# A change to a kernel

A Trainium2 kernel in Tile for eight cores. Each change is traced through the code before it is run; then its result is given, and at the end why.

## The inputs

From the reference program:

~~~python
D_MODEL = 1024
BATCH = 1
SEQ = 1024
DEPTH = 1
CHUNK = 64
N_MEM = 256
MEM_HEADS = 4
MEM_HEAD_DIM = D_MODEL // MEM_HEADS
MIX_WIDTH = D_MODEL
HG_WIDTH = MIX_WIDTH // 2
HG_HEADS = 4
HG_HEAD_DIM = HG_WIDTH // HG_HEADS
SB_WIDTH = MIX_WIDTH - HG_WIDTH
SB_HEADS = 8
SB_HEAD_DIM = SB_WIDTH // SB_HEADS
SB_BLOCK = 128
D_FF = 2816
IN_COLS = 4 * HG_WIDTH + 3 * SB_WIDTH
EPS = 1e-6
kernel_name = "hybrid_hgrn2_stickbreaking_macaron_layer"
_drawn_inputs = setup_float32
def setup_float32(seed: int = 0) -> dict:
    key = jax.random.key(0)
    ks = jax.random.split(key, 24)
    f32 = jnp.float32
    def w(k, shape, fan_in, gain=1.0):
        return (jax.random.normal(k, shape, f32) * (gain * fan_in ** -0.5)).astype(f32)
    def norm_gain(k, shape):
        return (1.0 + 0.02 * jax.random.normal(k, shape, f32)).astype(f32)
    return {
        "x": jax.random.normal(ks[0], (BATCH, SEQ, D_MODEL), f32),
        "mem": jax.random.normal(ks[1], (BATCH, N_MEM, D_MODEL), f32),
        "ffn1_norm": norm_gain(ks[2], (DEPTH, D_MODEL)),
        "ffn1_w_gu": w(ks[3], (DEPTH, D_MODEL, 2 * D_FF), D_MODEL),
        "ffn1_w_down": w(ks[4], (DEPTH, D_FF, D_MODEL), D_FF),
        "mix_norm": norm_gain(ks[5], (DEPTH, D_MODEL)),
        "w_in": w(ks[6], (DEPTH, D_MODEL, IN_COLS), D_MODEL),
        "hg_lb_raw": (0.5 * jax.random.normal(ks[7], (DEPTH + 1, HG_WIDTH), f32)).astype(f32),
        "hg_gnorm": norm_gain(ks[8], (DEPTH, HG_WIDTH)),
        "sb_gnorm": norm_gain(ks[9], (DEPTH, SB_WIDTH)),
        "w_out": w(ks[10], (DEPTH, MIX_WIDTH, D_MODEL), MIX_WIDTH),
        "mem_q_norm": norm_gain(ks[11], (DEPTH, D_MODEL)),
        "mem_kv_norm": norm_gain(ks[12], (DEPTH, D_MODEL)),
        "mem_w_q": w(ks[13], (DEPTH, D_MODEL, D_MODEL), D_MODEL),
        "mem_w_kv": w(ks[14], (DEPTH, D_MODEL, 2 * D_MODEL), D_MODEL),
        "mem_w_o": w(ks[15], (DEPTH, D_MODEL, D_MODEL), D_MODEL),
        "ffn2_norm": norm_gain(ks[16], (DEPTH, D_MODEL)),
        "ffn2_w_gu": w(ks[17], (DEPTH, D_MODEL, 2 * D_FF), D_MODEL),
        "ffn2_w_down": w(ks[18], (DEPTH, D_FF, D_MODEL), D_FF),
        "final_norm": norm_gain(ks[19], (D_MODEL,)),
    }
def setup_float32(seed=0):
    import zlib
    import numpy as np
    out = dict(_drawn_inputs(seed))
    spreads = {}
    factors = {'ffn1_norm': 5.357,
     'mix_norm': 2.816,
     'hg_gnorm': 8.0,
     'sb_gnorm': 14.311,
     'mem_q_norm': 8.0,
     'mem_kv_norm': 8.0,
     'ffn2_norm': 8.0,
     'final_norm': 8.052}
    for name, (base, spread) in spreads.items():
        noise = np.random.default_rng([zlib.crc32(name.encode()), seed]).standard_normal(out[name].shape)
        drawn = base * np.exp(spread * noise) if base else spread * noise
        out[name] = __import__('jax').numpy.asarray(drawn.astype(out[name].dtype))
    for name, factor in factors.items():
        out[name] = (out[name] * factor).astype(out[name].dtype)
    return out
def setup_inputs():
    return {k: jnp.asarray(v).astype(jnp.bfloat16) for k, v in setup_float32(0).items()}
~~~

## The kernel

This version passes the check below. Parts that the changes do not touch are left out, as marked.

~~~python
from concourse import mybir
import concourse.bass as bass
from concourse.masks import make_identity
BF = mybir.dt.bfloat16
F32 = mybir.dt.float32
H = mybir.dt.float16
A = mybir.ActivationFunctionType
ALU = mybir.AluOpType
AX = mybir.AxisListType
ET = mybir.EngineType
ALL = [list(range(8))]
EPS = 1e-6
RC = 63488
R2 = RC + 15872
R3 = R2 + 49152
E0 = 33792
# ... lines 17 to 19 left out
def kernel(tc, ins, outs):
    nc = tc.nc
    with (
        tc.sbuf_pool(name="P", bufs=1) as P,
        tc.sbuf_pool(name="R", bufs=1) as R,
# ... lines 25 to 31 stand in the diff
    V, S, G, T = nc.vector, nc.scalar, nc.gpsimd, nc.tensor
    pid = nc.sync.partition_id()
    flight = []
    def rt(shape, dt, off, name):
        return R.tile(shape, dt, name=name, offset=off)
    def mm():
        return PSM.tile([128, 512], F32, name="mm")
    def acc():
        return PSA.tile([128, 512], F32, name="acc")
    def trp(dt=H):
        return PST.tile([128, 8, 128], dt, name="tr")
    def load(o, i):
        ins_ = nc.sync.dma_start(out=o, in_=i)
        if len(flight) >= IN_FLIGHT:
            tc.add_manual_dep(ins_.ins, flight[-IN_FLIGHT].ins.name,
# ... lines 47 to 50 left out
    def copy(eng, o, i):
        if eng is S:
            S.activation(o, i, A.Copy)
        else:
            eng.tensor_copy(o, i)
    def bc(ap, n):
        return ap.unsqueeze(2).to_broadcast([ap.shape[0], ap.shape[1], n])
    def mid_bc(ap, n, m):
        return ap.unsqueeze(1).to_broadcast([ap.shape[0], n, m])
    def bcast(cc, dst, src, sem, kind="rearrange", pattern="R p S f -> S p R f"):
        cc.remote_dma_broadcast_einops(dst[:], src[:], remote_sem=sem, **{kind: pattern})
    r1 = rt([128, 8, 256], H, RC, "r1")
    r2 = rt([128, 8, 96], H, RC + 4096, "r2")
    qT = rt([64, 8, 128], H, RC + 5632, "qT")
    kT = rt([64, 8, 128], H, RC + 7680, "kT")
    vr = rt([128, 8, 64], H, RC + 9728, "vr")
    fr = rt([128, 8, 128], H, RC + 10752, "fr")
    qr = rt([128, 8, 128], H, RC + 12800, "qr")
    ir = rt([128, 8, 64], H, RC + 14848, "ir")
# ... lines 70 to 76 stand in the diff
    wg1h = wg1[:].bitcast(H)
    wgv = ins["ffn1_w_gu"][0].rearrange("(k p) (two c) -> p k two c", p=128, two=2)
# ... lines 79 to 84 stand in the diff
            load(wg1[:, ks, 256 * two:256 * two + 256], wgv[:, ks, two, bass.ds(pid * 256, 256)])
    for t in range(1, 8):
        load(xs[t][:], x3[t])
    for two in range(2):
# ... lines 89 to 94 stand in the diff
    V.tensor_copy(ident_h[:], ident[:])
    onesf = P.tile([128, 128], F32, name="onesf")
    V.memset(onesf[:], 1.0)
# ... lines 98 to 101 left out
    def pow_rstd(dst):
        V.tensor_scalar(dst, dst, 1.0 / 1024, EPS, op0=ALU.mult, op1=ALU.add)
        G.tensor_tensor(dst, dst, mhalf[:, 0:dst.shape[1]], op=ALU.pow)
    vps = trp(BF)
    T.transpose(vps[:, 0, 0:8], vrow[0:8, :], ident[0:8, 0:8])
# ... lines 107 to 123 stand in the diff
            xt = rt([128, 8, 128], BF, 16384 + 2048 * t, f"xT{t}")
            ps = trp(BF)
            for k in range(8):
                T.transpose(ps[:, k, :], xs[t][:, k * 128:(k + 1) * 128], ident[:])
            copy(V, xt[:], ps[:])
            xT.append(xt)
        def gate_up(t, a, c0, w):
            ps = mm()
            for k in range(8):
                T.matmul(ps[:, 0:2 * w], xT[t][:, k, :], wg1h[:, k, c0:c0 + 2 * w], start=(k == 0), stop=(k == 7))
            so = (t % 2) * 256
            S.activation(sil[:, so:so + w], ps[:, 0:w], A.Silu, scale=ss1[:, t:t + 1])
# ... lines 136 to 180 stand in the diff
        mT = rt([128, 8, 256], H, 53760, "mT")
        wd1 = []
        wdv = ins["ffn1_w_down"][0].rearrange("(n two p) c -> n p two c", p=128, two=2)
        for n in range(11):
            w = rt([128, 2, 1024], BF, R2 + 4096 * n, f"wd1_{n}")
# ... lines 186 to 188 left out
            if n == 1:
# ... lines 190 to 192 left out
                wkvv = ins["mem_w_kv"][0].rearrange("(k p) (two c) -> p k two c", p=128, two=2)
                for two in range(2):
                    load(wkv[:, :, two, :], wkvv[:, :, two, bass.ds(pid * 128, 128)])
            if n == 8:
                xown = P.tile([128, 1024], BF, name="xr0")
# ... lines 198 to 220 stand in the diff
            T.matmul(ps[:, 0:256], wkv[:, k, 0, :], mT[:, k, :], start=(k == 0), stop=(k == 7))
        S.activation(kvs[:, 0:256], ps[:, 0:256], A.Copy)
        for n in range(2):
            ps = mm()
# ... lines 225 to 230 stand in the diff
        r2f = r2[:].rearrange("p r f -> p (r f)")
        def transposes(dst, src, c0, n, eng):
            ps = trp()
# ... lines 234 to 256 stand in the diff
                pow_rstd(dst)
# ... lines 258 to 304 stand in the diff
                V.tensor_tensor(d4[:, :, hh, :], psv[p0], mid_bc(rbf[p0], 4, 128), op=ALU.mult)
        def proj_N(n, dst):
            ps = mm()
# ... lines 308 to 318 stand in the diff
        V.tensor_tensor(lbw[:, 0:1], vt[:, 44:45], vt[:, 45:46], op=ALU.subtract)
        V.tensor_scalar(lbw[:, 1:2], lbw[:, 0:1], 40.0, -40.0, op0=ALU.min, op1=ALU.max)
        e = rt([128, 1024], F32, 18432, "e")
        L1 = rt([128, 1024], F32, 22528, "L1")
        L2 = rt([128, 1024], F32, 26624, "L2")
        B = rt([128, 1024], F32, 30720, "B")
        S.activation(lbw[:, 2:3], lbw[:, 1:2], A.Exp)
        S.activation(lbw[:, 3:4], lbw[:, 2:3], A.Ln, bias=1.0)
        V.tensor_tensor(lbw[:, 4:5], lbw[:, 1:2], lbw[:, 3:4], op=ALU.subtract)
        S.activation(lbw[:, 5:6], lbw[:, 4:5], A.Exp)
        frf = fr[:].rearrange("p r t -> p (r t)")
        qrf = qr[:].rearrange("p r t -> p (r t)")
        V.tensor_scalar(frf, frf, -1.0, 44.0, op0=ALU.mult, op1=ALU.min)
# ... lines 332 to 373 stand in the diff
        load(ghg[:], ins["hg_gnorm"][0].partition_broadcast(128))
        wout = rt([128, 8, 1024], BF, R2, "wout")
        wmq = rt([128, 8, 1024], BF, R2 + 16384, "wmq")
        wmo = rt([128, 8, 1024], BF, R2 + 32768, "wmo")
        for w, n in ((wout, "w_out"), (wmq, "mem_w_q"), (wmo, "mem_w_o")):
# ... lines 379 to 383 left out
        def load_wg2(b):
            w = rt([128, 2, 8, 352], BF, R3 + 11264 * b if b < 5 else 11264 * (b - 5), f"wg2_{b}")
            for two in range(2):
                for kh in range(2):
                    load(w[:, two, 4 * kh:4 * kh + 4, :], wg2v[:, 4 * kh:4 * kh + 4, two, b, :])
# ... lines 389 to 395 stand in the diff
        off.append(off[-1])
        sp = rt([128, 4608], H, 0, "sp")
        sw = rt([128, 4608], H, 9216, "sw")
        qTn = rt([64, 1024], H, 32768, "qTn")
        qTf = qT[:].rearrange("p r t -> p (r t)")
        S.preload_act_table_set("softplus")
        pieces = []
# ... lines 403 to 409 left out
        for j, c, w in pieces:
            ps = mm()
            o = off[j] + c
            T.matmul(ps[:, 0:w], kT[:, j, :], qTf[:, j * 128 + c:j * 128 + c + w], start=True, stop=(c > 0),
                     skip_group_check=True)
            if c == 0:
                T.matmul(ps[:, 0:128], ident[:], mneg[:], start=False, stop=True, skip_group_check=True)
            S.activation(sp[:, o:o + w], ps[:, 0:w], A.Softplus, scale=0.125)
            lo = max(c, 128)
            if lo < c + w:
                V.tensor_tensor(sp[:, off[j] + lo:o + w], sp[:, off[j] + lo:o + w],
# ... lines 421 to 455 stand in the diff
            for cc_ in range(4):
                c = 4 * g + cc_
                for i in range(4):
                    n = 32 * (i + 1)
                    T.matmul(psv[0:n, cc_, 32 * i:32 * i + 32],
# ... lines 461 to 478 stand in the diff
                     skip_group_check=True)
            if c == 0:
                T.matmul(ps[:, 0:128], ident[:], mpos[:], start=False, stop=False, skip_group_check=True)
            lo = max(c, 128)
            if lo < c + w:
                T.matmul(ps[:, lo - c:w], mstr[:], sp[:, off[j + 1] + lo - 128:off[j + 1] + c + w - 128],
# ... lines 485 to 497 stand in the diff
    for b in range(5, 8):
# ... lines 499 to 512 stand in the diff
    hst = P.tile([128, 12], F32, name="hst")
    def head_norm(src, nh, hd, c0, dst):
        f = src[:].rearrange("p r v -> p (r v)")
        V.tensor_tensor(sqh[:], f, f, op=ALU.mult)
        st = hst[:, c0:c0 + nh]
        V.tensor_reduce(st, sqh[:].rearrange("p (h d) -> p h d", h=nh), AX.X, ALU.add)
        S.activation(st, st, A.Ln, scale=1.0 / hd, bias=epst[:])
# ... lines 520 to 562 stand in the diff
            for dc in range(2):
                r_ = (2 * g + hh) * 2 + dc
                T.matmul(psv[:, hh, :], q2T[:, r_, :], kva[:, r_, 0:256], start=(dc == 0), stop=(dc == 1))
        mx = mst[:, 2 * g:2 * g + 2]
        V.tensor_reduce(mx, psv, AX.X, ALU.max)
        V.tensor_scalar(mx, mx, rs3[:], -1.0, op0=ALU.mult, op1=ALU.mult)
        for hh in range(2):
# ... lines 570 to 585 stand in the diff
            r_ = 4 * g + r4
            for n in range(2):
# ... lines 588 to 639 stand in the diff
~~~

## The check

Each version is built for the chip and then run in the instruction-level simulator with its race detector on. The run must end, and the outputs must be finite and agree with the reference within bounds. A version can fail by a data race, a semaphore race, a deadlock, NaN or inf, wrong values, a read of memory that it has not written, or a refusal by the build. The simulator fills memory that was never written with NaN and refuses most reads of bytes that still belong to an earlier tile. Tile gives a tile its slot at its first write; tiles of one tag take their slots in the order in which the code first writes them, while other ready work may be reordered; a deadlock over slots is found when the kernel is built.

## Change 1, to the kernel above

~~~diff
--- before.py
+++ after.py
@@ -25,7 +25,7 @@
         tc.psum_pool(name="PSA", bufs=2) as PSA,
         tc.psum_pool(name="PSM", bufs=4) as PSM,
         tc.psum_pool(name="PST", bufs=2) as PST,
-        tc.manual_schedule(engines={ET.Pool, ET.SP, ET.Activation}),
+        tc.manual_schedule(engines={ET.Pool, ET.SP, ET.Activation, ET.DVE, ET.PE}),
     ):
         body(tc, nc, ins, outs[0], P, R, PSA, PSM, PST)
 def body(tc, nc, ins, out, P, R, PSA, PSM, PST):
@@ -70,7 +70,6 @@
     kva = P.tile([128, 8, 512], H, name="kva")
     osr = P.tile([128, 8, 64], H, name="osr")
     ohr = P.tile([128, 8, 64], H, name="ohr")
-    S.preload_act_table_set("silu_and_others")
     x3 = ins["x"][0].rearrange("(t p) c -> t p c", p=128)
     xs = [rt([128, 1024], BF, 2048 * t, f"x{t}") for t in range(8)]
     wg1 = rt([128, 8, 704], BF, 32768, "wg1")
@@ -79,6 +78,11 @@
     vrow = P.tile([46, 128], BF, name="vrow")
     load(xs[0][:], x3[0])
     S.dma_start(out=vrow[0:8, :], in_=ins["ffn1_norm"][0].rearrange("(k p) -> k p", p=128))
+    S.preload_act_table_set("silu_and_others")
+    for i, n in enumerate(("mix_norm", "mem_q_norm", "mem_kv_norm", "ffn2_norm")):
+        S.dma_start(out=vrow[8 * i + 8:8 * i + 16, :], in_=ins[n][0].rearrange("(k p) -> k p", p=128))
+    S.dma_start(out=vrow[40:44, :], in_=ins["sb_gnorm"][0].rearrange("(k p) -> k p", p=128))
+    S.dma_start(out=vrow[44:46, :], in_=ins["hg_lb_raw"][:, :])
     for kh in range(2):
         ks = slice(4 * kh, 4 * kh + 4)
         for two in range(2):
@@ -89,6 +93,13 @@
         load(wg1[:, :, 512 + 96 * two:608 + 96 * two], wgv[:, :, two, bass.ds(pid * 96 + 2048, 96)])
     zer = P.tile([128, 128], BF, name="zer")
     V.memset(zer[:], 0.0)
+    warm = P.tile([128, 512], BF, name="hT")
+    V.memset(warm[:], 0.0)
+    def keep_warm(n):
+        ps = acc()
+        for _ in range(n):
+            T.matmul(ps[:], zer[:], warm[:], start=True, stop=True)
+    keep_warm(10)
     ident = P.tile([128, 128], BF, name="ident")
     make_identity(nc, ident[:])
     ident_h = P.tile([128, 128], H, name="ident_h")
@@ -107,17 +118,15 @@
     vt0 = P.tile([128, 8], F32, name="vt0")
     V.tensor_copy(vt0[:], vps[:, 0, 0:8])
     cc1 = tc.collective(replica_groups=ALL,
-                        shared_outs=[t[:] for t in (r1, r2, kva, fr, qT, kT, vr, qr, ir, ohr, osr)], sems=8)
+                        shared_outs=[t[:] for t in (r1, r2, kva, fr, qT, kT, vr, qr, ir, ohr, osr)], sems=9)
     with cc1 as cc:
-        s_r1, s_r2, s_kv, s_f, s_sb, s_qi, s_oh, s_os = cc.sems
+        s_r1, s_r2, s_kv, s_f, s_sb, s_q, s_iv, s_oh, s_os = cc.sems
         ss1 = P.tile([128, 8], F32, name="ss1")
         sqj = P.tile([128, 1024], BF, name="sqj")
         a1 = rt([128, 8, 256], H, 44032, "a1")
         a2 = rt([128, 8, 96], H, 48128, "a2")
         sil = P.tile([128, 512], H, name="sil")
         xT = []
-        for k in range(8):
-            V.tensor_scalar(wg1h[:, k, 0:512], wg1[:, k, 0:512], vt0[:, k:k + 1], None, op0=ALU.mult)
         def prep(t):
             S.activation(sqj[:], xs[t][:], A.Square, accum_out=ss1[:, t:t + 1])
             pow_rstd(ss1[:, t:t + 1])
@@ -136,45 +145,11 @@
             V.scalar_tensor_tensor(a[:, t, :], ps[:, w:2 * w], ss1[:, t:t + 1], sil[:, so:so + w],
                                    op0=ALU.mult, op1=ALU.mult)
         prep(0)
+        for k in range(4):
+            V.tensor_scalar(wg1h[:, k, 0:512], wg1[:, k, 0:512], vt0[:, k:k + 1], None, op0=ALU.mult)
         prep(1)
-        for t in range(8):
-            if t + 2 < 8:
-                prep(t + 2)
-            gate_up(t, a1, 0, 256)
-        bcast(cc, r1, a1, s_r1)
-        for i, n in enumerate(("mix_norm", "mem_q_norm", "mem_kv_norm", "ffn2_norm")):
-            S.dma_start(out=vrow[8 * i + 8:8 * i + 16, :], in_=ins[n][0].rearrange("(k p) -> k p", p=128))
-        S.dma_start(out=vrow[40:44, :], in_=ins["sb_gnorm"][0].rearrange("(k p) -> k p", p=128))
-        S.dma_start(out=vrow[44:46, :], in_=ins["hg_lb_raw"][:, :])
-        for k in range(8):
-            V.tensor_scalar(wg1h[:, k, 512:704], wg1[:, k, 512:704], vt0[:, k:k + 1], None, op0=ALU.mult)
-        for t in range(8):
-            gate_up(t, a2, 512, 96)
-        bcast(cc, r2, a2, s_r2)
-        trii = P.tile([128, 128], H, name="trii")
-        G.memset(trii[:], 1.0)
-        G.affine_select(out=trii[:], in_=trii[:], compare_op=ALU.is_ge, fill=0.0, base=0,
-                        pattern=[[-1, 128]], channel_multiplier=1)
-        mstr = P.tile([128, 128], H, name="mstr")
-        G.memset(mstr[:], 1.0)
-        G.affine_select(out=mstr[:], in_=mstr[:], compare_op=ALU.is_gt, fill=0.0, base=0,
-                        pattern=[[1, 128]], channel_multiplier=-1)
-        mincl = P.tile([128, 128], H, name="mincl")
-        G.memset(mincl[:], 1.0)
-        G.affine_select(out=mincl[:], in_=mincl[:], compare_op=ALU.is_ge, fill=0.0, base=0,
-                        pattern=[[1, 128]], channel_multiplier=-1)
-        mneg = P.tile([128, 128], BF, name="mneg")
-        G.memset(mneg[:], 0.0)
-        G.affine_select(out=mneg[:], in_=mneg[:], compare_op=ALU.is_gt, fill=-1e6, base=0,
-                        pattern=[[1, 128]], channel_multiplier=-1)
-        mpos = P.tile([128, 128], BF, name="mpos")
-        G.memset(mpos[:], 0.0)
-        G.affine_select(out=mpos[:], in_=mpos[:], compare_op=ALU.is_gt, fill=1e6, base=0,
-                        pattern=[[1, 128]], channel_multiplier=-1)
-        vps = trp(BF)
-        T.transpose(vps[:, 0, 0:46], vrow[:, :], ident[0:46, 0:46])
-        vt = P.tile([128, 46], F32, name="vt")
-        V.tensor_copy(vt[:], vps[:, 0, 0:46])
+        for k in range(4, 8):
+            V.tensor_scalar(wg1h[:, k, 0:512], wg1[:, k, 0:512], vt0[:, k:k + 1], None, op0=ALU.mult)
         wkv = rt([128, 8, 2, 128], BF, R3 + 49152, "wkv")
         mem = rt([128, 2, 1024], BF, 49664, "mem")
         memh = mem[:].bitcast(H)
@@ -198,23 +173,60 @@
                 load(xown[:], ins["x"][0][bass.ds(pid * 128, 128), :])
         winv = ins["w_in"][0].rearrange("(k p) c -> p k c", p=128)
         wg_in = {}
-        for i, (n, c0) in enumerate((("f", 512), ("sq", 2048), ("sk", 2560), ("sv", 3072), ("q", 0), ("i", 1024), ("g", 1536))):
+        for i, (n, c0) in enumerate((("f", 512), ("sq", 2048), ("sk", 2560), ("q", 0), ("i", 1024), ("sv", 3072), ("g", 1536))):
             w = rt([128, 8, 512], BF, R3 + 8192 * i, f"win_{n}")
             for half in range(4):
                 ks = slice(2 * half, 2 * half + 2)
                 load(w[:, ks, :], winv[:, ks, c0:c0 + 512])
             wg_in[n] = w
         ssm = P.tile([128, 2], F32, name="ssm")
-        for t in range(2):
-            S.activation(sqj[:], mem[:, t, :], A.Square, accum_out=ssm[:, t:t + 1])
-        S.preload_act_table_set("natural_log_exp_and_others")
-        pow_rstd(ssm[:])
-        for t in range(2):
+        for t in range(8):
+            if t + 2 < 8:
+                prep(t + 2)
+            gate_up(t, a1, 0, 256)
+            if t == 4:
+                trii = P.tile([128, 128], H, name="trii")
+                G.memset(trii[:], 1.0)
+                G.affine_select(out=trii[:], in_=trii[:], compare_op=ALU.is_ge, fill=0.0, base=0,
+                                pattern=[[-1, 128]], channel_multiplier=1)
+                mstr = P.tile([128, 128], H, name="mstr")
+                G.memset(mstr[:], 1.0)
+                G.affine_select(out=mstr[:], in_=mstr[:], compare_op=ALU.is_gt, fill=0.0, base=0,
+                                pattern=[[1, 128]], channel_multiplier=-1)
+                mincl = P.tile([128, 128], H, name="mincl")
+                G.memset(mincl[:], 1.0)
+                G.affine_select(out=mincl[:], in_=mincl[:], compare_op=ALU.is_ge, fill=0.0, base=0,
+                                pattern=[[1, 128]], channel_multiplier=-1)
+                mneg = P.tile([128, 128], BF, name="mneg")
+                G.memset(mneg[:], 0.0)
+                G.affine_select(out=mneg[:], in_=mneg[:], compare_op=ALU.is_gt, fill=-1e6, base=0,
+                                pattern=[[1, 128]], channel_multiplier=-1)
+                mpos = P.tile([128, 128], BF, name="mpos")
+                G.memset(mpos[:], 0.0)
+                G.affine_select(out=mpos[:], in_=mpos[:], compare_op=ALU.is_gt, fill=1e6, base=0,
+                                pattern=[[1, 128]], channel_multiplier=-1)
+                vps = trp(BF)
+                T.transpose(vps[:, 0, 0:46], vrow[:, :], ident[0:46, 0:46])
+                vt = P.tile([128, 46], F32, name="vt")
+                V.tensor_copy(vt[:], vps[:, 0, 0:46])
+            if t == 5:
+                for k in range(8):
+                    V.tensor_scalar(wg1h[:, k, 512:704], wg1[:, k, 512:704], vt0[:, k:k + 1], None, op0=ALU.mult)
+            if t == 6:
+                for m in range(2):
+                    S.activation(sqj[:], mem[:, m, :], A.Square, accum_out=ssm[:, m:m + 1])
+                pow_rstd(ssm[:])
+        bcast(cc, r1, a1, s_r1)
+        def mem_T(t):
             V.tensor_scalar(memh[:, t, :], mem[:, t, :], ssm[:, t:t + 1], None, op0=ALU.mult)
             ps = trp()
             for k in range(8):
                 T.transpose(ps[:, k, :], memh[:, t, k * 128:(k + 1) * 128], ident_h[:])
             V.tensor_tensor(mT[:, :, t * 128:(t + 1) * 128], ps[:], bc(vt[:, 24:32], 128), op=ALU.mult)
+        for t in range(3):
+            gate_up(t, a2, 512, 96)
+            if t < 2:
+                mem_T(t)
         kvs = P.tile([128, 512], H, name="kvs")
         ps = mm()
         for k in range(8):
@@ -225,6 +237,10 @@
             for k in range(8):
                 T.matmul(ps[:, 0:128], mT[:, k, n * 128:(n + 1) * 128], wkv[:, k, 1, :], start=(k == 0), stop=(k == 7))
             S.activation(kvs[:, 256 + n * 128:384 + n * 128], ps[:, 0:128], A.Copy)
+        for t in range(3, 8):
+            gate_up(t, a2, 512, 96)
+        S.preload_act_table_set("natural_log_exp_and_others")
+        bcast(cc, r2, a2, s_r2)
         bcast(cc, kva, kvs, s_kv, "repeat", "R p f -> S p R f")
         aT = rt([128, 22, 128], H, 57856, "aT")
         r1f = r1[:].rearrange("p r f -> p (r f)")
@@ -234,23 +250,25 @@
             for c in range(n):
                 T.transpose(ps[:, c, :], src[:, c * 128:(c + 1) * 128], ident_h[:])
             copy(eng, dst[:, c0:c0 + n, :], ps[:, 0:n, :])
+        y0, y1 = acc(), acc()
+        def down(y, h, lo, hi):
+            for c in range(lo, hi):
+                T.matmul(y[:], aT[:, c, :], wd1[c // 2][:, c % 2, h * 512:(h + 1) * 512],
+                         start=(c == 0), stop=(c == 21))
         cc.wait_inc(s_r1, 16, acquire=[r1[:]])
         transposes(aT, r1f[:, 0:1024], 0, 8, V)
         transposes(aT, r1f[:, 1024:2048], 8, 8, S)
+        for h, y in ((0, y0), (1, y1)):
+            down(y, h, 0, 16)
         cc.wait_inc(s_r2, 16, acquire=[r2[:]])
         transposes(aT, r2f[:, :], 16, 6, V)
-        y0, y1 = acc(), acc()
-        for lo, hi in ((0, 16), (16, 22)):
-            for h, y in ((0, y0), (1, y1)):
-                for c in range(lo, hi):
-                    T.matmul(y[:], aT[:, c, :], wd1[c // 2][:, c % 2, h * 512:(h + 1) * 512],
-                             start=(c == 0), stop=(c == 21))
+        for h, y in ((0, y0), (1, y1)):
+            down(y, h, 16, 22)
         ssr = P.tile([128, 16], F32, name="ssr")
-        def finish_residual(y0, y1, scale, xin, xout, col):
-            for h, y in ((0, y0), (1, y1)):
-                sl = slice(h * 512, (h + 1) * 512)
-                V.scalar_tensor_tensor(xout[:, sl], y[:], scale, xin[:, sl], op0=ALU.mult, op1=ALU.add)
-                S.activation(sqj[:, sl], xout[:, sl], A.Square, accum_out=ssr[:, col + h:col + h + 1])
+        def residual(h, y, scale, xin, xout, col):
+            sl = slice(h * 512, (h + 1) * 512)
+            V.scalar_tensor_tensor(xout[:, sl], y[:], scale, xin[:, sl], op0=ALU.mult, op1=ALU.add)
+            S.activation(sqj[:, sl], xout[:, sl], A.Square, accum_out=ssr[:, col + h:col + h + 1])
         def rstd_of(dst, col, pool):
             V.tensor_tensor(dst, ssr[:, col:col + 1], ssr[:, col + 1:col + 2], op=ALU.add)
             if pool:
@@ -258,47 +276,46 @@
             else:
                 S.activation(dst, dst, A.Ln, scale=1.0 / 1024, bias=epst[:])
                 S.activation(dst, dst, A.Exp, scale=-0.5)
-        def normT(xb, g0):
+        def residual_T(y0, y1, scale, xin, xout, col, g0):
             hT = P.tile([128, 8, 128], H, name="hT")
-            for h in range(2):
+            for h, y in ((0, y0), (1, y1)):
+                residual(h, y, scale, xin, xout, col)
                 ps = trp()
                 for c in range(4):
-                    T.transpose(ps[:, c, :], xb[:, (4 * h + c) * 128:(4 * h + c + 1) * 128], ident_h[:])
+                    T.transpose(ps[:, c, :], xout[:, (4 * h + c) * 128:(4 * h + c + 1) * 128], ident_h[:])
                 V.tensor_tensor(hT[:, 4 * h:4 * h + 4, :], ps[:, 0:4, :],
                                 bc(vt[:, g0 + 4 * h:g0 + 4 * h + 4], 128), op=ALU.mult)
             return hT
+        def col_proj(w, c0, hT, after=None):
+            ps = mm()
+            psv = ps[:].rearrange("p (h t) -> p h t", h=4)
+            for c in range(4):
+                for k in range(4):
+                    T.matmul(psv[:, c, :], w[:, k, c0 + c * 128:c0 + (c + 1) * 128], hT[:, k, :],
+                             start=(k == 0), stop=False, skip_group_check=True)
+            for c in range(4):
+                for k in range(4, 8):
+                    T.matmul(psv[:, c, :], w[:, k, c0 + c * 128:c0 + (c + 1) * 128], hT[:, k, :],
+                             start=False, stop=(k == 7), skip_group_check=True)
+            return psv
         x1 = P.tile([128, 1024], H, name="xr1")
-        finish_residual(y0, y1, 0.5, xown, x1, 0)
-        h2T = normT(x1, 8)
+        h2T = residual_T(y0, y1, 0.5, xown, x1, 0, 8)
         rs2 = P.tile([128, 1], F32, name="rs2")
         rstd_of(rs2[:], 0, True)
         dg = P.tile([128, 128], F32, name="dg")
         V.tensor_scalar(dg[:], ident[:], rs2[:], None, op0=ALU.mult)
-        rbp = mm()
-        T.matmul(rbp[:, 0:128], onesf[:], dg[:], start=True, stop=True)
         rbf = P.tile([128, 128], F32, name="rbf")
-        S.activation(rbf[:], rbp[:, 0:128], A.Copy)
         sqs = rt([64, 8, 128], H, 34816, "sqs")
         sks = rt([64, 8, 128], H, 36864, "sks")
         vs = rt([128, 8, 64], H, 38912, "vs")
         fs = rt([128, 8, 128], H, 39936, "fs")
         qs = rt([128, 8, 128], H, 41984, "qs")
         is_ = rt([128, 8, 64], H, 44032, "is")
-        def proj_T(n):
-            ps = mm()
-            psv = ps[:].rearrange("p (h t) -> p h t", h=4)
-            for c in range(4):
-                for k in range(8):
-                    T.matmul(psv[:, c, :], wg_in[n][:, k, c * 128:(c + 1) * 128], h2T[:, k, :],
-                             start=(k == 0), stop=(k == 7))
-            return psv
-        def proj_hg(n, dst):
-            psv = proj_T(n)
+        def proj_hg(psv, dst):
             for d in range(2):
                 V.tensor_tensor(dst[:].rearrange("p (h d) t -> p h d t", d=2)[:, :, d, :], psv,
                                 mid_bc(rbf[:], 4, 128), op=ALU.mult)
-        def proj_sb(n, dst):
-            psv = proj_T(n)
+        def proj_sb(psv, dst):
             d4 = dst[:].rearrange("d (c h) t -> d c h t", h=2)
             for hh in range(2):
                 p0 = slice(64 * hh, 64 * hh + 64)
@@ -308,11 +325,15 @@
             for k in range(8):
                 T.matmul(ps[:], h2T[:, k, :], wg_in[n][:, k, :], start=(k == 0), stop=(k == 7))
             S.activation(dst, ps[:], A.Copy, scale=rs2[:])
-        proj_hg("f", fs)
+        pf = col_proj(wg_in["f"], 0, h2T)
+        rbp = mm()
+        T.matmul(rbp[:, 0:128], onesf[:], dg[:], start=True, stop=True)
+        S.activation(rbf[:], rbp[:, 0:128], A.Copy)
+        proj_hg(pf, fs)
         bcast(cc, fr, fs, s_f)
-        proj_sb("sq", sqs)
+        proj_sb(col_proj(wg_in["sq"], 0, h2T), sqs)
         bcast(cc, qT, sqs, s_sb)
-        proj_sb("sk", sks)
+        proj_sb(col_proj(wg_in["sk"], 0, h2T), sks)
         bcast(cc, kT, sks, s_sb)
         cc.wait_inc(s_f, 16, acquire=[fr[:]])
         lbw = P.tile([128, 8], F32, name="lbw")
@@ -332,42 +353,14 @@
         S.activation(e[:], frf, A.Exp)
         S.activation(L1[:], e[:], A.Ln, bias=1.0)
         S.activation(L2[:], e[:], A.Ln, scale=lbw[:, 5:6], bias=1.0)
+        Lk = rt([128, 1024], F32, 53248, "Lk")
+        V.scalar_tensor_tensor(Lk[:], frf, lbw[:, 3:4], L1[:], op0=ALU.subtract, op1=ALU.subtract)
+        proj_hg(col_proj(wg_in["q"], 0, h2T), qs)
+        bcast(cc, qr, qs, s_q)
+        proj_N("i", is_[:].rearrange("p s f -> p (s f)"))
+        bcast(cc, ir, is_, s_iv)
         proj_N("sv", vs[:].rearrange("p s f -> p (s f)"))
-        bcast(cc, vr, vs, s_sb)
-        proj_hg("q", qs)
-        bcast(cc, qr, qs, s_qi)
-        proj_N("i", is_[:].rearrange("p s f -> p (s f)"))
-        bcast(cc, ir, is_, s_qi)
-        V.tensor_tensor_scan(B[:], L2[:], L1[:], 0.0, op0=ALU.add, op1=ALU.subtract)
-        V.scalar_tensor_tensor(L1[:], frf, lbw[:, 3:4], L1[:], op0=ALU.subtract, op1=ALU.subtract)
-        Bs = B[:].rearrange("p (n t) -> p n t", t=32)
-        B4 = B[:].rearrange("p (c i t) -> p c i t", c=8, i=4)
-        mids = B4[:, :, :, 15]
-        D = rt([128, 1024], F32, 26624, "D")
-        Eq = rt([128, 1024], BF, 45056, "Eq")
-        Kb = rt([128, 8, 4, 32], BF, 47104, "Kb")
-        Qm = rt([128, 1024], BF, 49152, "Qm")
-        Qi = rt([128, 8, 4, 32], BF, 51200, "Qi")
-        V.tensor_tensor(D[:].rearrange("p (n t) -> p n t", t=32), Bs, Bs[:, :, 15:16].to_broadcast([128, 32, 32]),
-                        op=ALU.subtract)
-        S.activation(Eq[:], D[:], A.Exp)
-        ww = P.tile([128, 8, 4, 4], F32, name="ww")
-        wwh = P.tile([128, 8, 4, 4], BF, name="wwh")
-        fsc = P.tile([128, 7, 4], F32, name="fsc")
-        fsh = P.tile([128, 7, 4], BF, name="fsh")
-        dcy = P.tile([128, 8], F32, name="dcy")
-        V.tensor_tensor(ww[:], mids.unsqueeze(3).to_broadcast([128, 8, 4, 4]),
-                        mids.unsqueeze(2).to_broadcast([128, 8, 4, 4]), op=ALU.subtract)
-        V.tensor_scalar(ww[:], ww[:], 0.0, None, op0=ALU.min)
-        S.activation(wwh[:], ww[:], A.Exp)
-        V.tensor_tensor(fsc[:], B4[:, 1:8, :, 15], B4[:, 0:7, 3, 15:16].to_broadcast([128, 7, 4]), op=ALU.subtract)
-        S.activation(fsh[:], fsc[:], A.Exp)
-        V.memset(dcy[:, 0:1], 0.0)
-        S.activation(dcy[:, 1:8], fsc[:, :, 3], A.Exp)
-        V.tensor_tensor(L1[:], L1[:], D[:], op=ALU.subtract)
-        S.activation(Kb[:].rearrange("p c i t -> p (c i t)"), L1[:], A.Exp)
-        dcb = rt([128, 64, 8], F32, 20480, "dcb")
-        G.tensor_copy(dcb[:], mid_bc(dcy[:], 64, 8))
+        bcast(cc, vr, vs, s_iv)
         gx = rt([128, 512], H, 57856, "gx")
         proj_N("g", gx[:])
         ghg = rt([128, 512], BF, 58880, "ghg")
@@ -389,7 +382,29 @@
             wg2.append(w)
         for b in range(5):
             load_wg2(b)
-        cc.wait_inc(s_sb, 48, acquire=[qT[:], kT[:], vr[:]])
+        V.tensor_tensor_scan(B[:], L2[:], L1[:], 0.0, op0=ALU.add, op1=ALU.subtract)
+        Bs = B[:].rearrange("p (n t) -> p n t", t=32)
+        B4 = B[:].rearrange("p (c i t) -> p c i t", c=8, i=4)
+        mids = B4[:, :, :, 15]
+        D = rt([128, 1024], F32, 26624, "D")
+        Eq = rt([128, 1024], BF, 45056, "Eq")
+        Kb = rt([128, 8, 4, 32], BF, 47104, "Kb")
+        Qm = rt([128, 1024], BF, 49152, "Qm")
+        Qi = rt([128, 8, 4, 32], BF, 51200, "Qi")
+        V.tensor_tensor(D[:].rearrange("p (n t) -> p n t", t=32), Bs, Bs[:, :, 15:16].to_broadcast([128, 32, 32]),
+                        op=ALU.subtract)
+        V.tensor_tensor(Lk[:], Lk[:], D[:], op=ALU.subtract)
+        ww = P.tile([128, 8, 4, 4], F32, name="ww")
+        wwh = P.tile([128, 8, 4, 4], BF, name="wwh")
+        fsc = P.tile([128, 7, 4], F32, name="fsc")
+        fsh = P.tile([128, 7, 4], BF, name="fsh")
+        dcy = P.tile([128, 8], F32, name="dcy")
+        V.tensor_tensor(ww[:], mids.unsqueeze(3).to_broadcast([128, 8, 4, 4]),
+                        mids.unsqueeze(2).to_broadcast([128, 8, 4, 4]), op=ALU.subtract)
+        V.tensor_scalar(ww[:], ww[:], 0.0, None, op0=ALU.min)
+        V.tensor_tensor(fsc[:], B4[:, 1:8, :, 15], B4[:, 0:7, 3, 15:16].to_broadcast([128, 7, 4]), op=ALU.subtract)
+        V.memset(dcy[:, 0:1], 0.0)
+        cc.wait_inc(s_sb, 32, acquire=[qT[:], kT[:]])
         off = [0]
         for j in range(8):
             off.append(off[-1] + (8 - j) * 128)
@@ -421,35 +436,46 @@
                                 sp[:, off[j + 1] + lo - 128:off[j + 1] + c + w - 128], op=ALU.add)
         V.tensor_scalar(qTn[:], qTf, -0.125, None, op0=ALU.mult)
         S.preload_act_table_set("natural_log_exp_and_others")
-        cc.wait_inc(s_qi, 32, acquire=[qr[:], ir[:]])
-        V.tensor_tensor(Qm[:], qrf, Eq[:], op=ALU.mult)
+        S.activation(wwh[:], ww[:], A.Exp)
+        S.activation(Kb[:].rearrange("p c i t -> p (c i t)"), Lk[:], A.Exp)
+        S.activation(Eq[:], D[:], A.Exp)
+        S.activation(fsh[:], fsc[:], A.Exp)
+        S.activation(dcy[:, 1:8], fsc[:, :, 3], A.Exp)
         Qm4 = Qm[:].rearrange("p (c i t) -> p c i t", c=8, i=4)
-        Ki = [None]
-        ko = 53248
-        for i in (3, 1, 2):
+        Ki = [Kb, None, None, None]
+        for i, ko, eng in ((3, 53248, V), (1, 55296, G), (2, 56320, G)):
             ki = rt([128, 8, i + 1, 32], BF, ko, f"ki{i}")
-            ko += 512 * (i + 1)
-            V.tensor_tensor(ki[:], Kb[:, :, 0:i + 1, :], wwh[:, :, i, 0:i + 1].unsqueeze(3).to_broadcast([128, 8, i + 1, 32]),
-                            op=ALU.mult)
-            Ki.append(ki)
-        Ki = [Kb, Ki[2], Ki[3], Ki[1]]
+            eng.tensor_tensor(ki[:], Kb[:, :, 0:i + 1, :],
+                              wwh[:, :, i, 0:i + 1].unsqueeze(3).to_broadcast([128, 8, i + 1, 32]), op=ALU.mult)
+            Ki[i] = ki
+        dcb = rt([128, 64, 8], F32, 20480, "dcb")
+        G.tensor_copy(dcb[:], mid_bc(dcy[:], 64, 8))
         KdN = rt([128, 8, 128], BF, 18432, "KdN")
-        ps = trp(BF)
-        for c in range(8):
-            T.transpose(ps[:, c, :], Ki[3][:, c, :, :].rearrange("p i t -> p (i t)"), ident[:])
-        V.tensor_copy(KdN[:], ps[:])
-        V.tensor_tensor(Qi[:, 1:8, :, :].rearrange("p c i t -> p (c i) t"),
-                        Qm4[:, 1:8, :, :].rearrange("p c i t -> p (c i) t"),
-                        bc(fsh[:].rearrange("p c i -> p (c i)"), 32), op=ALU.mult)
-        kvp = mm()
-        kvp3 = kvp[:].rearrange("p (v c) -> p v c", c=8)
-        for c in range(8):
-            T.matmul(kvp3[:, :, c], KdN[:, c, :], ir[:, c, :], start=True, stop=True, skip_group_check=True)
         Sal = rt([128, 64, 8], BF, 22528, "Sal")
-        V.tensor_tensor_scan(Sal[:].rearrange("p v c -> p (v c)"), dcb[:].rearrange("p v c -> p (v c)"),
-                             kvp[:], 0.0, op0=ALU.mult, op1=ALU.add)
         At = rt([128, 8, 128], H, 23552, "At")
-        for g in range(2):
+        oss = rt([128, 8, 64], H, 30720, "oss")
+        ohs = rt([128, 8, 64], H, 31744, "ohs")
+        op_ = acc()
+        opv = op_[:].rearrange("p (c v) -> p c v", c=8)
+        def hg_state():
+            ps = trp(BF)
+            for c in range(8):
+                T.transpose(ps[:, c, :], Ki[3][:, c, :, :].rearrange("p i t -> p (i t)"), ident[:])
+            cc.wait_inc(s_q, 16, acquire=[qr[:]])
+            V.tensor_tensor(Qm[:], qrf, Eq[:], op=ALU.mult)
+            V.tensor_copy(KdN[:], ps[:])
+            V.tensor_tensor(Qi[:, 1:8, :, :].rearrange("p c i t -> p (c i) t"),
+                            Qm4[:, 1:8, :, :].rearrange("p c i t -> p (c i) t"),
+                            bc(fsh[:].rearrange("p c i -> p (c i)"), 32), op=ALU.mult)
+        def hg_kv():
+            cc.wait_inc(s_iv, 32, acquire=[ir[:], vr[:]])
+            kvp = mm()
+            kvp3 = kvp[:].rearrange("p (v c) -> p v c", c=8)
+            for c in range(8):
+                T.matmul(kvp3[:, :, c], KdN[:, c, :], ir[:, c, :], start=True, stop=True, skip_group_check=True)
+            V.tensor_tensor_scan(Sal[:].rearrange("p v c -> p (v c)"), dcb[:].rearrange("p v c -> p (v c)"),
+                                 kvp[:], 0.0, op0=ALU.mult, op1=ALU.add)
+        def hg_att(g):
             ps = mm()
             psv = ps[:].rearrange("p (c t) -> p c t", c=4)
             T.matmul(ps[:], zer[:], Qm[:, 0:512], start=True, stop=False, skip_group_check=True)
@@ -461,18 +487,16 @@
                              Ki[i][:, c, 0:i + 1, :].rearrange("p i t -> p (i t)"), Qm4[:, c, i, :],
                              start=False, stop=(cc_ == 3 and i == 3), skip_group_check=True)
             V.tensor_tensor(At[:, 4 * g:4 * g + 4, :], psv, mid_bc(mincl[:], 4, 128), op=ALU.mult)
-        op_ = acc()
-        opv = op_[:].rearrange("p (c v) -> p c v", c=8)
-        for c in range(8):
-            T.matmul(opv[:, c, :], At[:, c, :], ir[:, c, :], start=True, stop=(c == 0))
-            if c:
-                T.matmul(opv[:, c, :], Qi[:, c, :, :].rearrange("p i t -> p (i t)"), Sal[:, :, c - 1],
-                         start=False, stop=True)
-        oss = rt([128, 8, 64], H, 30720, "oss")
-        ohs = rt([128, 8, 64], H, 31744, "ohs")
-        V.tensor_copy(ohs[:].rearrange("p c v -> p (c v)"), op_[:])
-        bcast(cc, ohr, ohs, s_oh)
-        for j, c, w in pieces:
+        def hg_out():
+            for c in range(8):
+                T.matmul(opv[:, c, :], At[:, c, :], ir[:, c, :], start=True, stop=(c == 0))
+                if c:
+                    T.matmul(opv[:, c, :], Qi[:, c, :, :].rearrange("p i t -> p (i t)"), Sal[:, :, c - 1],
+                             start=False, stop=True)
+            V.tensor_copy(ohs[:].rearrange("p c v -> p (c v)"), op_[:])
+            bcast(cc, ohr, ohs, s_oh)
+        ops = acc()
+        def sb_weights(j, c, w):
             ps = mm()
             o = off[j] + c
             T.matmul(ps[:, 0:w], kT[:, j, :], qTn[:, j * 128 + c:j * 128 + c + w], start=True, stop=False,
@@ -485,13 +509,28 @@
                          start=False, stop=False, skip_group_check=True)
             T.matmul(ps[:, 0:w], trii[:], sp[:, o:o + w], start=False, stop=True, skip_group_check=True)
             S.activation(sw[:, o:o + w], ps[:, 0:w], A.Exp, scale=-1.0)
-        ops = acc()
-        for i in range(8):
-            for j in range(i + 1):
+        def sb_values(j):
+            for i in range(j, 8):
                 o = off[j] + (i - j) * 128
-                T.matmul(ops[:, i * 64:(i + 1) * 64], sw[:, o:o + 128], vr[:, j, :], start=(j == 0), stop=(j == i))
+                T.matmul(ops[:, i * 64:(i + 1) * 64], sw[:, o:o + 128], vr[:, j, :], start=(j == i), stop=(j == 0),
+                         skip_group_check=True)
+        hg_steps = {3: hg_state, 5: hg_kv, 6: lambda: hg_att(0), 7: lambda: hg_att(1), 9: hg_out}
+        for n, (j, c, w) in enumerate(pieces):
+            sb_weights(j, c, w)
+            if n in hg_steps:
+                hg_steps[n]()
+        for j in reversed(range(8)):
+            sb_values(j)
         V.tensor_copy(oss[:].rearrange("p c v -> p (c v)"), ops[:])
         bcast(cc, osr, oss, s_os)
+        ge = rt([128, 512], F32, 59904, "ge")
+        gs = rt([128, 512], H, 61952, "gs")
+        V.tensor_scalar(ge[:], gx[:], -1.0, 44.0, op0=ALU.mult, op1=ALU.min)
+        S.activation(ge[:], ge[:], A.Exp)
+        S.activation(ge[:], ge[:], A.Ln, bias=1.0)
+        S.activation(gs[:], ge[:], A.Exp, scale=-1.0)
+        V.tensor_tensor(gx[:], gx[:], ghg[:], op=ALU.mult)
+        V.tensor_tensor(gx[:], gx[:], gs[:], op=ALU.mult)
         cc.wait_inc(s_kv, 16, acquire=[kva[:]])
         cc.wait_inc(s_oh, 16, acquire=[ohr[:]])
         cc.wait_inc(s_os, 16, acquire=[osr[:]])
@@ -499,14 +538,6 @@
         load_wg2(b)
     wd2 = []
     wdv2 = ins["ffn2_w_down"][0].rearrange("(n two p) c -> n p two c", p=128, two=2)
-    ge = rt([128, 512], F32, 59904, "ge")
-    V.tensor_scalar(ge[:], gx[:], -1.0, 44.0, op0=ALU.mult, op1=ALU.min)
-    S.activation(ge[:], ge[:], A.Exp)
-    S.activation(ge[:], ge[:], A.Ln, bias=1.0)
-    gs = rt([128, 512], H, 61952, "gs")
-    S.activation(gs[:], ge[:], A.Exp, scale=-1.0)
-    V.tensor_tensor(gx[:], gx[:], ghg[:], op=ALU.mult)
-    V.tensor_tensor(gx[:], gx[:], gs[:], op=ALU.mult)
     sqh = rt([128, 512], BF, E0 + 0, "sqh")
     on = rt([128, 1024], H, E0 + 2048, "on")
     oT = rt([128, 8, 128], H, E0 + 4096, "oT")
@@ -520,43 +551,36 @@
         S.activation(st, st, A.Exp, scale=-0.5)
         V.tensor_tensor(dst.rearrange("p (h d) -> p h d", h=nh), f.rearrange("p (h d) -> p h d", h=nh),
                         bc(st, hd), op=ALU.mult)
+    y0, y1 = acc(), acc()
+    def w_out(lo, hi):
+        for h, y in ((0, y0), (1, y1)):
+            for c in range(lo, hi):
+                T.matmul(y[:], oT[:, c, :], wout[:, c, h * 512:(h + 1) * 512], start=(c == 0), stop=(c == 7))
     head_norm(ohr, 4, 128, 8, on[:, 0:512])
     V.tensor_tensor(on[:, 0:512], on[:, 0:512], gx[:], op=ALU.mult)
     ps = trp()
     for c in range(4):
         T.transpose(ps[:, c, :], on[:, c * 128:(c + 1) * 128], ident_h[:])
     V.tensor_copy(oT[:, 0:4, :], ps[:, 0:4, :])
+    w_out(0, 4)
     head_norm(osr, 8, 64, 0, on[:, 512:1024])
     ps = trp()
     for c in range(4):
         T.transpose(ps[:, c, :], on[:, 512 + c * 128:640 + c * 128], ident_h[:])
     V.tensor_tensor(oT[:, 4:8, :], ps[:, 0:4, :], bc(vt[:, 40:44], 128), op=ALU.mult)
-    y0 = acc()
-    y1 = acc()
-    order = [0, 1, 2, 3, 4, 5, 6, 7]
-    for lo in (0, 4):
-        for h, y in ((0, y0), (1, y1)):
-            for n in range(lo, lo + 4):
-                c = order[n]
-                T.matmul(y[:], oT[:, c, :], wout[:, c, h * 512:(h + 1) * 512], start=(n == 0), stop=(n == 7))
+    w_out(4, 8)
     x2 = P.tile([128, 1024], H, name="xr0")
-    finish_residual(y0, y1, 1.0, x1, x2, 2)
-    h3T = normT(x2, 16)
+    h3T = residual_T(y0, y1, 1.0, x1, x2, 2, 16)
     rs3 = P.tile([128, 1], F32, name="rs3")
     rstd_of(rs3[:], 2, False)
     V.tensor_scalar(rs3[:], rs3[:], 0.0625, None, op0=ALU.mult)
     q2T = rt([128, 8, 128], H, E0 + 6144, "q2T")
-    for g in range(2):
-        ps = mm()
-        psv = ps[:].rearrange("p (h t) -> p h t", h=4)
-        for c in range(4):
-            for k in range(8):
-                T.matmul(psv[:, c, :], wmq[:, k, (4 * g + c) * 128:(4 * g + c + 1) * 128], h3T[:, k, :],
-                         start=(k == 0), stop=(k == 7))
-        copy(S if g else V, q2T[:, 4 * g:4 * g + 4, :], psv)
     pr = rt([128, 4, 256], H, E0 + 8192, "pr")
     mst = P.tile([128, 12], F32, name="mst")
-    for g in range(2):
+    pT = rt([128, 8, 128], H, E0 + 10240, "pT")
+    o2T = rt([128, 8, 128], H, E0 + 12288, "o2T")
+    dgh = P.tile([128, 4, 128], H, name="sil")
+    def scores(g):
         ps = mm()
         psv = ps[:].rearrange("p (h n) -> p h n", h=2)
         for hh in range(2):
@@ -570,16 +594,19 @@
             h = 2 * g + hh
             S.activation(pr[:, h, :], psv[:, hh, :], A.Exp, scale=rs3[:], bias=mst[:, h:h + 1],
                          accum_out=mst[:, 4 + h:5 + h])
-    V.reciprocal(mst[:, 8:12], mst[:, 4:8])
-    V.tensor_tensor(pr[:], pr[:], bc(mst[:, 8:12], 256), op=ALU.mult)
-    pT = rt([128, 8, 128], H, E0 + 10240, "pT")
-    ps = trp()
-    for h in range(4):
-        for n in range(2):
-            T.transpose(ps[:, 2 * h + n, :], pr[:, h, n * 128:(n + 1) * 128], ident_h[:])
-    copy(V, pT[:], ps[:])
-    o2T = rt([128, 8, 128], H, E0 + 12288, "o2T")
-    for g in range(2):
+    def probs_T(g):
+        V.reciprocal(mst[:, 8 + 2 * g:10 + 2 * g], mst[:, 4 + 2 * g:6 + 2 * g])
+        for hh in range(2):
+            h = 2 * g + hh
+            V.tensor_scalar(dgh[:, h, :], ident_h[:], mst[:, 8 + h:9 + h], None, op0=ALU.mult)
+        ps = mm()
+        psv = ps[:].rearrange("p (r t) -> p r t", r=4)
+        for hh in range(2):
+            h = 2 * g + hh
+            for n in range(2):
+                T.matmul(psv[:, 2 * hh + n, :], pr[:, h, n * 128:(n + 1) * 128], dgh[:, h, :], start=True, stop=True)
+        copy(S if g else V, pT[:, 4 * g:4 * g + 4, :], psv)
+    def values(g):
         ps = mm()
         psv = ps[:].rearrange("p (r t) -> p r t", r=4)
         for r4 in range(4):
@@ -588,52 +615,82 @@
                 T.matmul(psv[:, r4, :], kva[:, r_, 256 + n * 128:384 + n * 128], pT[:, (r_ // 2) * 2 + n, :],
                          start=(n == 0), stop=(n == 1))
         copy(S if g else V, o2T[:, 4 * g:4 * g + 4, :], psv)
-    y0 = acc()
-    y1 = acc()
-    for h, y in ((0, y0), (1, y1)):
-        for c in range(8):
-            T.matmul(y[:], o2T[:, c, :], wmo[:, c, h * 512:(h + 1) * 512], start=(c == 0), stop=(c == 7))
+    copy(V, q2T[:, 0:4, :], col_proj(wmq, 0, h3T))
+    psv = col_proj(wmq, 512, h3T)
+    scores(0)
+    copy(S, q2T[:, 4:8, :], psv)
+    scores(1)
+    probs_T(0)
+    values(0)
+    probs_T(1)
+    values(1)
+    y0, y1 = acc(), acc()
+    for lo, hi in ((0, 4), (4, 8)):
+        for h, y in ((0, y0), (1, y1)):
+            for c in range(lo, hi):
+                T.matmul(y[:], o2T[:, c, :], wmo[:, c, h * 512:(h + 1) * 512], start=(c == 0), stop=(c == 7))
     for n in range(11):
         w = rt([128, 2, 1024], BF, R2 + 4096 * n, f"wd2_{n}")
         for two in range(2):
             load(w[:, two, :], wdv2[n][:, two, :])
         wd2.append(w)
     x3_ = P.tile([128, 1024], H, name="xr1")
-    finish_residual(y0, y1, 1.0, x2, x3_, 4)
-    h4T = normT(x3_, 32)
+    h4T = residual_T(y0, y1, 1.0, x2, x3_, 4, 32)
+    S.preload_act_table_set("silu_and_others")
     rs4 = P.tile([128, 1], F32, name="rs4")
     rstd_of(rs4[:], 4, True)
-    S.preload_act_table_set("silu_and_others")
     gfin = rt([128, 1024], BF, E0 + 27648, "gfin")
     S.dma_start(out=gfin[:], in_=ins["final_norm"][:].partition_broadcast(128))
     af = rt([128, 2816], H, E0 + 14336, "af")
+    sil = P.tile([128, 512], H, name="sil")
     aT2 = rt([128, 22, 128], H, E0 + 19968, "aT2")
+    done = 0
     for b in range(8):
         pg = mm()
         pu = mm()
         for two, p_ in ((0, pg), (1, pu)):
             for k in range(8):
                 T.matmul(p_[:, 0:352], h4T[:, k, :], wg2[b][:, two, k, :], start=(k == 0), stop=(k == 7))
+        ready = 352 * b // 128
+        if ready > done:
+            transposes(aT2, af[:, done * 128:ready * 128], done, ready - done, V)
+            done = ready
         sl = sil[:, 0:352]
         S.activation(sl, pg[:, 0:352], A.Silu, scale=rs4[:])
         V.scalar_tensor_tensor(af[:, b * 352:(b + 1) * 352], pu[:, 0:352], rs4[:], sl,
                                op0=ALU.mult, op1=ALU.mult)
-    yall = rt([128, 8, 1024], BF, R3, "yall")
-    with tc.collective(replica_groups=ALL, shared_outs=[yall[:]], sems=1) as cc:
-        for c0, n, eng in ((0, 4, V), (4, 4, S), (8, 4, V), (12, 4, S), (16, 3, V), (19, 3, S)):
-            transposes(aT2, af[:, c0 * 128:(c0 + n) * 128], c0, n, eng)
-        y0 = acc()
-        y1 = acc()
-        for h, y in ((0, y0), (1, y1)):
-            for c in range(22):
-                T.matmul(y[:], aT2[:, c, :], wd2[c // 2][:, c % 2, h * 512:(h + 1) * 512],
-                         start=(c == 0), stop=(c == 21))
-        x4 = rt([128, 1024], F32, E0 + 0, "x4")
-        finish_residual(y0, y1, 0.5, x3_, x4, 6)
-        rs5 = P.tile([128, 1], F32, name="rs5")
+    y0, y1 = acc(), acc()
+    def down2(y, h, lo, hi):
+        for c in range(lo, hi):
+            T.matmul(y[:], aT2[:, c, :], wd2[c // 2][:, c % 2, h * 512:(h + 1) * 512],
+                     start=(c == 0), stop=(c == 21))
+    x4 = rt([128, 1024], F32, E0 + 0, "x4")
+    u0 = rt([128, 512], H, E0 + 4096, "u0")
+    u1 = rt([128, 514], BF, E0 + 5120, "u1")
+    ya0 = rt([128, 8, 512], H, R3, "ya0")
+    ya1 = rt([128, 8, 514], BF, R3 + 8192, "ya1")
+    yn = rt([128, 8, 512], BF, R3 + 16416, "yn")
+    rs5 = P.tile([128, 1], F32, name="rs5")
+    with tc.collective(replica_groups=ALL, shared_outs=[ya0[:], ya1[:]], sems=2) as cc:
+        s_y0, s_y1 = cc.sems
+        down2(y0, 0, 0, 19)
+        transposes(aT2, af[:, 19 * 128:22 * 128], 19, 3, V)
+        down2(y0, 0, 19, 22)
+        residual(0, y0, 0.5, x3_, x4, 6)
+        V.tensor_tensor(u0[:], x4[:, 0:512], gfin[:, 0:512], op=ALU.mult)
+        bcast(cc, ya0, u0, s_y0, "repeat", "R p f -> S p R f")
+        down2(y1, 1, 0, 22)
+        residual(1, y1, 0.5, x3_, x4, 6)
         rstd_of(rs5[:], 6, True)
-        yb = rt([128, 1024], BF, E0 + 25600, "yb")
-        V.scalar_tensor_tensor(yb[:], x4[:], rs5[:], gfin[:], op0=ALU.mult, op1=ALU.mult)
-        bcast(cc, yall, yb, cc.sems[0], "repeat", "R p f -> S p R f")
-        cc.wait_inc(cc.sems[0], 16, acquire=[yall[:]])
-    nc.sync.dma_start(out=out[0].rearrange("(r p) c -> p r c", p=128), in_=yall[:])
+        V.tensor_copy(u1[:, 512:514].bitcast(F32), rs5[:])
+        V.scalar_tensor_tensor(u1[:, 0:512], x4[:, 512:1024], rs5[:], gfin[:, 512:1024], op0=ALU.mult, op1=ALU.mult)
+        bcast(cc, ya1, u1, s_y1, "repeat", "R p f -> S p R f")
+        cc.wait_inc(s_y0, 16, acquire=[ya0[:]])
+        cc.wait_inc(s_y1, 16, acquire=[ya1[:]])
+    ov = out[0].rearrange("(r p) c -> p r c", p=128)
+    for q in range(2):
+        nc.sync.dma_start(out=ov[:, 4 * q:4 * q + 4, 512:1024], in_=ya1[:, 4 * q:4 * q + 4, 0:512])
+    for r in range(8):
+        V.tensor_scalar(yn[:, r, :], ya0[:, r, :], ya1[:, r, 512:514].bitcast(F32), None, op0=ALU.mult)
+        if r % 4 == 3:
+            nc.sync.dma_start(out=ov[:, r - 3:r + 1, 0:512], in_=yn[:, r - 3:r + 1, :])
~~~

### Trace

1. Hunks in order.
 - `manual_schedule` adds DVE and PE.
 - The `vrow` DMAs move up; `warm` takes tag "hT"; `keep_warm(10)` uses PSA.
 - `sems=9`: s_sb loses vr, and s_q and s_iv are new.
 - FFN1 preparation, the masks, `vt`, and mem normalisation interleave with `gate_up`.
 - `win_*` is reordered; `mem_T` is split out.
 - `down` is split around s_r2; `residual_T` replaces `normT`; `col_proj` replaces `proj_T`.
 - `Lk` is new at 53248; HG work becomes closures run between `sb_weights` pieces.
 - `sb_values(j)` replaces the i-outer loop over `ops`; the gate moves earlier.
 - `w_out`, `scores`, `probs_T`, `values` and `dgh` (tag "sil") are new.
 - FFN2 transposes interleave. The output is split into `ya0`, `ya1` and `yn` on two semaphores.

2. Does PE or DVE program order close a slot cycle early on? `keep_warm` writes one acc tile that nothing reads, so it is free once its ten matmuls end. `y0` and `y1` come next over two PSA slots. DVE runs prep(0), scale k 0–3, prep(1), scale k 4–7, and only then is `gate_up(0)`'s product needed. For t=0 the order is prep(2), gate_up(0); for t=5, prep(7), gate_up(5), then columns 512:704 are scaled; a2 reads those columns only after the loop. `win_g` at R3+49152 shares bytes with `wkv` (4096 bytes there), so its load waits for the `wkv` matmuls. Those need `mT`, `vt`, `mem` and xT, whose loads all stand earlier. No cycle appears.

3. Are the moved names written before they are read? `vt` is made at t=4 from all 46 `vrow` rows, which were DMAed earlier, and `mem_T` first reads `vt[:, 24:32]` after the loop. `ssm` is filled at t=6. `rbf` is written after `pf` and before `proj_hg(pf, fs)`. Each is in order.

4. Are the semaphores consistent? s_sb receives two broadcasts, qT and kT, and the wait is 32. s_iv receives ir and vr, and the wait is 32 acquiring both. s_q receives one, and the wait is 16. Each wait stands after every broadcast it counts, so a core running the same order never waits on a broadcast issued behind its own wait. vr is first read in `sb_values`, after `hg_kv` at n=5 acquired it.

5. `col_proj`: do four column groups in one bank survive the split over k? `ps = mm()` is 128 x 512 fp32, exactly one 2 KiB bank, and `psv[:, c, :]` is 128 columns of it. The first pass has `start=(k == 0), stop=False`.
 - c=0: k=0 starts, then k=1..3 add. Columns 0–127 hold a sum over k 0..3 with their bits set.
 - c=1: k=0 with `start=True` on columns 128–255. The Trainium skill's PSUM page states that such a matmul clears the written bits of the whole 2 KiB bank over the quadrants written. The output spans 128 partitions, so all four quadrants clear. Columns 0–127 keep data but lose their bits.
 - c=2 clears c=1's bits, and c=3 clears c=2's.

 After the pass only columns 384–511 have bits set.

6. Second pass: c=0, k=4, `start=False`. The bit is clear, so this matmul overwrites the k 0..3 sum and sets the bit; k=5..7 then add. The final columns 0–127 are the sum over k 4..7 alone. c=1 and c=2 go the same way. c=3, k=4 finds its bits set and adds, so only c=3 is complete. No new tile or memset intervenes, and `skip_group_check=True` is passed, so the printed code asks for no group check. The removed `proj_T` ran all eight k for one c before the next c started; that order never left a group open while another cleared the bank.

7. Which results carry this? f, sq, sk and q all use `col_proj`, and both halves of `wmq`. Three of four 128-column groups lose half of the 1024-long contraction. That is not a rounding matter: decays, HG queries, stick-breaking scores and memory queries all change by an amount of the order of themselves. The values stay finite, as partial sums of finite products; f still passes `min` with 44.

8. `sb_values`: does the reversed loop share the fault? `ops` is again one bank, with eight groups of 64 columns and `start=(j == i)`.
 - j=7: i=7 starts and writes columns 448–511.
 - j=6: i=6 starts, clearing the bank's bits; i=7 with start False then overwrites the j=7 term.
 - j=3: i=3 starts and clears; i=4..7 overwrite all they held.
 - j=0: i=0 starts and clears; i=1..7 overwrite and keep only block 0's term.

 So `oss` for i≥1 holds just the j=0 contribution, dropping even the diagonal block. This is a second certain loss, independent of the first.

9. `hg_att` for comparison: a zero matmul with `start=True` covers the full bank, and every later matmul has start False. That survives. In `hg_out`, each c finishes its matmuls before the next c starts, so it also survives. In `probs_T` each group is a single start/stop matmul, so nothing is lost.

10. R pool overlaps. `Lk` is 53248–57344. `ki3` is 53248–55296, `ki1` up to 56320, `ki2` up to 57856. `Lk`'s last read is the Kb exponential, ahead of the ki writes. `u1` ends at E0+6148, over four bytes of `q2T` (E0+6144), whose reads end in `scores`. `ya1` takes 8224 bytes, ending at R3+16416 where `yn` begins.

11. `u1[:, 512:514].bitcast(F32)` starts 1024 bytes in, and each `ya1` row is 1028 bytes, so the fp32 scalar is 4-byte aligned. The low half of an fp32 seen as bf16 may look like NaN while a DMA moves it. The Trainium skill does not say whether a copy would be examined for that; a small doubt about E remains.

12. Weighing. Ordering, slots, waits and operands show no fault. Two PSUM accumulations lose terms on every schedule, since PE program order is what clears the bits: `col_proj` first, then `sb_values`. The chip raises no error for it and the numbers are finite. The forecast is that the run ends and the comparison with the reference fails.

Verdict before the run: it gives wrong values (chance of passing: 4 in 100).

### Result

The version produced NaN or inf.

~~~text
concourse.bass_interp.WorkerFailure: Worker process crashed during simulation: 4 (exit code 1)
Worker 4 raised bass_rust.NonfiniteError: u1_1806 has 1 nonfinite elements, 0.0015199416342412452%
~~~

## Trying a fix

Step 11 found it: worker 4's `u1_1806` has 128 x 514 = 65792 elements, and 1 is the reported 0.00152 percent: a bf16 half of `rs5` from the `bitcast(F32)` copy. Two finite bf16 parts cure that; steps 5, 6 and 8 hold and need bank-wide openings too.

~~~diff
--- before.py
+++ after.py
@@ -290,12 +290,14 @@
             ps = mm()
             psv = ps[:].rearrange("p (h t) -> p h t", h=4)
+            T.matmul(ps[:], zer[:], hT[:, 0:4, :].rearrange("p k t -> p (k t)"), start=True, stop=False,
+                     skip_group_check=True)
             for c in range(4):
                 for k in range(4):
                     T.matmul(psv[:, c, :], w[:, k, c0 + c * 128:c0 + (c + 1) * 128], hT[:, k, :],
-                             start=(k == 0), stop=False, skip_group_check=True)
+                             start=False, stop=False, skip_group_check=True)
             for c in range(4):
                 for k in range(4, 8):
                     T.matmul(psv[:, c, :], w[:, k, c0 + c * 128:c0 + (c + 1) * 128], hT[:, k, :],
-                             start=False, stop=(k == 7), skip_group_check=True)
+                             start=False, stop=(c == 3 and k == 7), skip_group_check=True)
             return psv
         x1 = P.tile([128, 1024], H, name="xr1")
@@ -513,5 +515,5 @@
             for i in range(j, 8):
                 o = off[j] + (i - j) * 128
-                T.matmul(ops[:, i * 64:(i + 1) * 64], sw[:, o:o + 128], vr[:, j, :], start=(j == i), stop=(j == 0),
+                T.matmul(ops[:, i * 64:(i + 1) * 64], sw[:, o:o + 128], vr[:, j, :], start=False, stop=(j == 0 and i == 7),
                          skip_group_check=True)
         hg_steps = {3: hg_state, 5: hg_kv, 6: lambda: hg_att(0), 7: lambda: hg_att(1), 9: hg_out}
@@ -520,4 +522,5 @@
             if n in hg_steps:
                 hg_steps[n]()
+        T.matmul(ops[:], zer[:], Qm[:, 0:512], start=True, stop=False, skip_group_check=True)
         for j in reversed(range(8)):
             sb_values(j)
@@ -683,5 +686,6 @@
         residual(1, y1, 0.5, x3_, x4, 6)
         rstd_of(rs5[:], 6, True)
-        V.tensor_copy(u1[:, 512:514].bitcast(F32), rs5[:])
+        V.tensor_copy(u1[:, 512:513], rs5[:])
+        V.tensor_tensor(u1[:, 513:514], rs5[:], u1[:, 512:513], op=ALU.subtract)
         V.scalar_tensor_tensor(u1[:, 0:512], x4[:, 512:1024], rs5[:], gfin[:, 512:1024], op0=ALU.mult, op1=ALU.mult)
         bcast(cc, ya1, u1, s_y1, "repeat", "R p f -> S p R f")
@@ -691,6 +695,8 @@
     for q in range(2):
         nc.sync.dma_start(out=ov[:, 4 * q:4 * q + 4, 512:1024], in_=ya1[:, 4 * q:4 * q + 4, 0:512])
+    rsa = P.tile([128, 8, 1], F32, name="mst")
+    V.tensor_tensor(rsa[:], ya1[:, :, 512:513], ya1[:, :, 513:514], op=ALU.add)
     for r in range(8):
-        V.tensor_scalar(yn[:, r, :], ya0[:, r, :], ya1[:, r, 512:514].bitcast(F32), None, op0=ALU.mult)
+        V.tensor_scalar(yn[:, r, :], ya0[:, r, :], rsa[:, r, :], None, op0=ALU.mult)
         if r % 4 == 3:
             nc.sync.dma_start(out=ov[:, r - 3:r + 1, 0:512], in_=yn[:, r - 3:r + 1, :])
~~~

A finite `rs5` gives two finite bf16 parts, and their fp32 sum restores it to about 16 bits. The zero matmuls set every bit of each bank with zeros, so later groups only add. `rsa` takes the slot of the dead `mst`, 32 bytes within 48. Sizes and waits stay the same. The remaining risk is a race or wrong value that the early stop hid. Chance of passing: 77 in 100.

The patched version passed the check.

The pass shows that the patched version runs to its end with finite outputs within bounds; it was not run on a chip. The patch cures both faults: no raw fp32 half crosses in bf16, and each shared bank is opened once, by a zero matmul. It gives up the exact fp32 `rs5` for a sum of two bf16 parts, and adds seven zero matmuls. No run tested the `rs5` edits, `col_proj` or `sb_values` alone.

## Why change 1 failed

The rule that decides the case comes from the message and the stated check: no element that a `"repeat"` broadcast like this one reads from its source may be nonfinite in the dtype of the view through which it is read, which for the broadcast of `u1` is bf16, since `src[:]` takes no bitcast. A raw fp32 in bf16 columns breaks it by chance, for the lower half is sixteen mantissa bits, and about 1 pattern in 256 reads as inf or NaN. Before the change `yb` carried only finished bf16 values.

On a chip the same-dtype copy would carry the bits to the fp32 `bitcast` read unchanged, so for this failure only the checker objects.

The second fault, which no run shows by itself, breaks the PSUM page's rule that `first_mm` clears the whole bank's bits on the quadrants written. The old loop over `ops` finished all `j` of one block before the next block started.

The trace in hindsight. Step 11 went wrong. It quoted `u1[:, 512:514].bitcast(F32)` and noted the low half could look like NaN, then left "a small doubt about E" without counting. One core has 128 low halves and eight cores 1,024. At about 1 in 256 that is four expected hits, so one is nearly certain, and the stated check fails NaN or inf. Step 12 then ranked a comparison made after the run above something met inside it, and its forecast "that the run ends" was false.

Steps 5, 6 and 8 found a second fault, sound by the PSUM page. The failing run stopped before any comparison, so it does not show the wrong values. The patched version lacks it: it opens each bank with the zero matmul that step 9 describes for `hg_att`, and every later matmul there has `start=False`.

Step 4 treats `wait_inc` as a wait that could stand before a send; by default it declares a count and holds later accesses of the acquired buffers. Its totals are right.

To carry over. When a change packs an fp32 value into bf16 columns by `bitcast`, count the low halves and take 1 in 256 as nonfinite when read as bf16; where a `"repeat"` broadcast like this one reads them through a bf16 view, rank that ahead of any final comparison.
